# A change to a kernel

A Trainium2 kernel in raw Bass. Each change is traced through the code before it is run; then its result is given, and at the end why.

## The inputs

From the reference program:

~~~python
D_MODEL = 1024
BATCH = 1
SEQ = 512
DEPTH = 2
BLOCK = 128
RET_HEADS = 4
RET_DIM = 128
SB_HEADS = 8
SB_DIM = 64
DIFF_HEADS = 8
DIFF_DIM = 64
REL_BUCKETS = 32
REL_MAX_DIST = 128
D_FF = 2816
CONV_W = 3
ALPHA = (2 * DEPTH) ** 0.25
BETA = (8 * DEPTH) ** -0.25
LN_EPS = 1e-5
ROPE_BASE = 10000.0
RET_W = RET_HEADS * RET_DIM
SB_W = SB_HEADS * SB_DIM
EVEN_IN = 4 * RET_W + 3 * SB_W
EVEN_SPLITS = [RET_W, 2 * RET_W, 3 * RET_W, 4 * RET_W, 4 * RET_W + SB_W, 4 * RET_W + 2 * SB_W]
DIFF_W = DIFF_HEADS * 2 * DIFF_DIM
ODD_IN = 3 * DIFF_W
N_EVEN = (DEPTH + 1) // 2
N_ODD = DEPTH // 2
DEPTH_2 = 1
MEM_LEN = 256
EPS = 1e-6
SSD_INNER = 2 * D_MODEL
SSD_HEAD_DIM = 64
SSD_HEADS = SSD_INNER // SSD_HEAD_DIM
SSD_GROUPS = 4
SSD_HPG = SSD_HEADS // SSD_GROUPS
SSD_STATE = 128
SSD_CONV = 5
SSD_CHUNK = 128
SSD_XBC = SSD_INNER + 2 * SSD_GROUPS * SSD_STATE
ATTN_HEAD_DIM = 64
ATTN_Q_HEADS = D_MODEL // ATTN_HEAD_DIM
ATTN_KV_HEADS = 4
ATTN_WINDOW = 128
ATTN_BLOCK = 128
def setup_inputs(seed=0):
    out = dict(first_inputs(seed))
    for name, value in second_inputs(seed + 1).items():
        if name != "x":
            out[name + "_2"] = value
    return out
def setup_inputs(seed=0):
    import zlib
    import numpy as np
    out = dict(_drawn_inputs(seed))
    spreads = {}
    factors = {'lam_q1': 8.0,
     'lam_q2': 2.918,
     'lam_k2': 4.496,
     'subln_g': 8.0,
     'conv_b': 4.76,
     'norm_mix_g_2': 3.53,
     'conv_b_2': 3.3,
     'ssd_norm_g_2': 5.574,
     'attn_sink_2': 64.0,
     'norm_xattn_g_2': 8.0,
     'norm_mem_g_2': 8.0,
     'norm_ffn_g_2': 4.266,
     'norm_final_g_2': 8.058,
     'd_skip_2': 8.0}
    for name, (base, spread) in spreads.items():
        noise = np.random.default_rng([zlib.crc32(name.encode()), seed]).standard_normal(out[name].shape)
        drawn = base * np.exp(spread * noise) if base else spread * noise
        out[name] = __import__('jax').numpy.asarray(drawn.astype(out[name].dtype))
    for name, factor in factors.items():
        out[name] = (out[name] * factor).astype(out[name].dtype)
    return out
~~~

## The kernel

This version passes the check below. Parts that the changes do not touch are left out, as marked.

~~~python
import math
from contextlib import ExitStack
import numpy as np
import concourse.bass as bass
from concourse import mybir
F32 = mybir.dt.float32
F32R = mybir.dt.float32r
ALU = mybir.AluOpType
ACT = mybir.ActivationFunctionType
AX_X = mybir.AxisListType.X
ds = bass.ds
P = 128
S = 512
# ... lines 14 to 18 left out
RET_H, SB_H, DIFF_H = 4, 8, 8
# ... lines 20 to 25 left out
RING = 4
BLK = 8
DOWN = (8, 8, 6)
STAGES = [
    ("even_in", 28, (8,)), ("even_out", 8, (8,)), ("up0", 44, (8,)), ("down0", 8, DOWN),
    ("odd_in", 24, (8,)), ("odd_out", 8, (8,)), ("up1", 44, (8,)), ("down1", 8, DOWN),
# ... lines 32 to 34 left out
]
# ... lines 36 to 47 stand in the diff
for _name, _n in [
# ... lines 49 to 59 left out
for _name, _n in [("ident", 128), ("ones", 128), ("tri", 128), ("past", 128), ("notpast", 128), ("negones", 128),
                  ("upto", 128), ("onward", 128)]:
    CONST[_name] = N_CONST
    N_CONST += _n
XH, XL = 0, 8
BIG = 16
RES = 60
TMP = 68
N_SLOTS = 76
HALF = 256
# ... lines 70 to 74 left out
        first = n.start if isinstance(n, slice) else n
        for start, count, tensor in self.regions:
# ... lines 77 to 80 left out
    def at(self, first, offset, lo=0, hi=S):
        if isinstance(offset, int):
            return self[:, first + offset, lo:hi]
        start, _, tensor = next(r for r in self.regions if r[0] <= first < r[0] + r[1])
        return tensor[:, ds(offset + (first - start), 1), lo:hi].rearrange("p a n -> p (a n)")
class Units:
    def __init__(self, base, i=0, per=0):
        self.base, self.i, self.per = base, i, per
# ... lines 89 to 101 left out
        self.bank, self.in_bank = bank, n
class Places:
    def __init__(self, first, second):
        self.first, self.second = first, second
# ... lines 106 to 109 left out
        self.ps, self.b = ps, b
# ... lines 111 to 113 left out
class Tiles:
    def __init__(self, base, i=0, per=0):
        self.base, self.i, self.per = base, i, per
    def __add__(self, k):
        return Tiles(self.base + k, self.i, self.per)
    @property
    def bank(self):
        return self.base % 2
    @property
    def in_bank(self):
        return self.i * (self.per // 2) + self.base // 2
def ffn_stage_numbers(stage):
    return {"up0": 0, "down0": 0, "up1": 1, "down1": 1, "ffn_in": 2, "ffn_out": 2}[stage]
def build(nc, dram, out):
    ctx = ExitStack()
    with ctx:
        base = (nc.sbuf_base + 63) // 64 * 64
        ctx.enter_context(nc.sbuf_tensor("arena_room", [P, N_SLOTS * S + 16], F32))
        def place(name, first, n, dtype):
            return first, n, nc.alloc_sbuf_tensor_at(name, [P, n, S], dtype, offset=base + first * S * 4)
        A = Slots(place("big", BIG, RES - BIG, F32), place("res_tmp", RES, N_SLOTS - RES, F32))
        AR = Slots(place("x_split", XH, BIG, F32R), place("big_r", BIG, RES - BIG, F32R))
# ... lines 136 to 141 stand in the diff
        acc = [ctx.enter_context(nc.psum_tensor(f"acc{b}", [P, S], F32)) for b in range(2)]
        ps = ctx.enter_context(nc.psum_tensor("ps", [P, 6, S], F32))
# ... lines 144 to 154 left out
        landed = [sem(f"w_landed{i}") for i in range(RING)]
        hi_done, lo_done, units_used = sem("w_hi_done"), sem("w_lo_done"), sem("w_units_used")
        acc += [PsBank(ps, b) for b in (2, 3)]
        acc_free = [sem(f"acc_free{b}") for b in range(4)]
        s = {}
        SHARED = {
# ... lines 161 to 197 left out
            "mem_log": ("ret_log", RET_H),
# ... lines 199 to 204 stand in the diff
        }
        def ev(name):
            name = SHARED.get(name, (name, 0))[0]
            if name not in s:
                s[name] = sem(name)
            return s[name]
        def nth(name, n):
            return n + SHARED[name][1]
# ... lines 213 to 215 left out
        def repeat(eng, n, body, peel=0):
            if n - peel > 1:
                with eng.Fori(0, n - peel) as i:
                    body(i)
            else:
                for i in range(n - peel):
                    body(i)
            for i in range(n - peel, n):
                body(i)
        def load_unit(sp, u, wait=True):
# ... lines 226 to 230 left out
        def split_hi(act, u):
            if isinstance(u.count, int) and u.count >= N_UNITS:
                return
            act.wait_ge(landed[u.slot], 16 * (u.in_slot + 1))
            if u.base >= RING:
                act.wait_ge(units_used, (u + (-RING)).count + 1)
            act.activation(w_hi[:, u.slot], w_raw[:, u.slot], ACT.Copy).then_inc(hi_done, 1)
        def split_lo(dve, u):
            if isinstance(u.count, int) and u.count >= N_UNITS:
                return
            dve.wait_ge(hi_done, u.count + 1)
            dve.tensor_tensor(w_lo[:, u.slot], w_raw[:, u.slot], w_hi[:, u.slot].bitcast(F32),
                              ALU.subtract).then_inc(lo_done, 1)
        def product_tile(pe, u, t, hi, lo, blocks=(8,), n=S, ready=None):
# ... lines 245 to 261 left out
        def tile_of(stage, j, i=0):
            if stage not in HEAD:
                return Tiles(TB[stage] + j, i, 4)
            if isinstance(i, int) and 4 * i + j < 4:
                return Tiles(TB[stage] + j) if j < 2 else Spare(j, HEAD[stage])
            return Tiles(TB[stage] + j - 2, i, 4)
        def half_tile(pe, u, t, hi, lo, blocks, h, start=True, free=True, done=False, tail=False,
                      ready=None, between=()):
# ... lines 270 to 294 left out
        def tail_pe(pe, stage, hi, lo, blocks, c):
            r, per = TAIL[stage], len(blocks)
            norm = [lambda e: ln_sum_pe(e, c, 0, stage), lambda e: ln_var_pe(e, c, 0)]
            for h in range(2):
                for n in range(KD - r, KD):
                    between = norm[n - (KD - r):][:1] if per == 1 else norm
                    half_tile(pe, Units(UB[stage] + per * n), tail_tile(stage, n, h), hi, lo, blocks, h,
                              done=(h == 1), tail=True, between=between if h == 1 else ())
        def head_pe(pe, stage, hi, lo, ready, c, before):
            norm = [lambda e: ln_sum_pe(e, c, 1, before), lambda e: ln_var_pe(e, c, 1)]
            for h in range(2):
                for j in range(4):
# ... lines 307 to 312 stand in the diff
        def linear_pe(pe, stage, hi, lo, blocks=(8,), n=S, ready=None):
            tiles = dict((a, b) for a, b, _ in STAGES)[stage]
            def body(i, ready=None):
                for j in range(4):
                    product_tile(pe, Units(UB[stage] + j * len(blocks), i, 4 * len(blocks)),
                                 Tiles(TB[stage] + j, i, 4), hi, lo, blocks, n, None if j else ready)
            if ready is None:
                repeat(pe, tiles // 4, body)
            else:
                body(0, ready)
                with pe.Fori(1, tiles // 4) as i:
                    body(i)
        def tile_done(eng, u, units=1):
            eng.wait_ge(units_used, u.count + units)
# ... lines 327 to 335 stand in the diff
        def half(h):
            return slice(HALF * h, HALF * h + HALF)
        def ln_sum_pe(pe, c, h, stage):
# ... lines 339 to 342 left out
            pe.matmul(ps[:, 0, half(h)], ones, A[:, RES + KD - 1, half(h)], start=False, stop=True).then_inc(ev("ln_sum"), 1)
# ... lines 344 to 349 left out
        def ln_square_act(act, c, h):
            n = LN_HALF[c] + h
            for k in range(KD):
                act.wait_ge(ev("ln_centred"), KD * n + k + 1)
                act.activation(A[:, TMP + k, half(h)], A[:, RES + k, half(h)], ACT.Square).then_inc(ev("ln_sq"), 1)
# ... lines 355 to 414 left out
            def scale(h, at=()):
                for k in range(KD):
                    if k == 0:
                        dve.wait_ge(ev("ln_rstd"), LN_HALF[c] + h + 1)
                    ln_scale_dve(dve, c, h, g, k)
                    if k:
                        ln_lo_dve(dve, c, h, b, k - 1)
                    if k in at:
                        at[k]()
                ln_lo_dve(dve, c, h, b, KD - 1)
# ... lines 425 to 476 left out
        def input_dve(dve):
            for k in range(KD):
                dve.wait_ge(ev("x_hi"), k + 1)
                dve.tensor_tensor(AR[:, XL + k], ps[:, k % 6], AR[:, XH + k].bitcast(F32),
                                  ALU.subtract).then_inc(ev("x_lo"), 1)
# ... lines 482 to 487 left out
        def even_in_pe(pe):
            def body(i, ready=None):
                for j in range(4):
                    product_tile(pe, Units(UB["even_in"] + j, i, 4), Tiles(TB["even_in"] + j, i, 4), XH, XL,
# ... lines 492 to 499 stand in the diff
                    u, t = Units(UB["even_in"] + j, i, 4), Tiles(TB["even_in"] + j, i, 4)
                    tile_done(act, u)
                    if 4 * i + j >= 2:
                        act.wait_ge(ev("rot_done"), 4 * i + j - 1)
# ... lines 504 to 527 stand in the diff
                j = n % 2
                u, t = Units(UB["even_in"] + n), Tiles(TB["even_in"] + n)
                dve.wait_ge(ev("rot_swap"), n + 1)
                y, x = A[:, BIG + n], A[:, TMP + j]
                dve.tensor_tensor(y, acc[t.bank][:], A[:, COS], ALU.mult).then_inc(acc_free[t.bank], 1)
# ... lines 533 to 547 stand in the diff
        def packed(h):
            return ps[:, 3 * (h % 2):3 * (h % 2) + 3].rearrange("p b n -> p (b n)")
        def work(h):
            return A[:, TMP + 3 * (h % 2):TMP + 3 * (h % 2) + 3].rearrange("p b n -> p (b n)")
# ... lines 552 to 562 left out
        def ret_sb_pe(pe):
# ... lines 564 to 598 left out
                def add(c, at, lhs, x):
                    n = x.shape[-1]
                    return pe.matmul(z[:, OFF[c] + at:OFF[c] + at + n], lhs, x, start=False, stop=True,
                                     skip_group_check=True)
# ... lines 603 to 609 left out
            def values(t, chunks):
# ... lines 611 to 615 left out
                for c in chunks:
                    for h in (2 * t, 2 * t + 1):
                        mm = pe.matmul(acc[t % 2][sb_half(h), c * P:S],
                                       A[:, SV + t, c * P + 64 * (h % 2):c * P + 64 * (h % 2) + 64],
                                       sb_work(h)[:, OFF[c]:OFF[c] + LEN[c]], start=(c == 0), stop=(c == 3),
                                       skip_group_check=True)
                        if c == 3:
                            mm.then_inc(ev("sb_o"), 1)
            ret_scores(0)
            ret_scores(1)
            stage_evacuated(pe, "even_in")
            for n in range(4):
                if n >= 2:
                    pe.wait_ge(ev("ev_vtok"), nth("ev_vtok", n - 1))
                turn_values(n, acc[n % 2])
            pe.wait_ge(ev("ret_w"), CH)
# ... lines 632 to 666 left out
            def out(h):
                act.wait_ge(ev("ret_o"), h + 1)
                act.activation(ret_out(h), acc[h % 2][:], ACT.Copy).then_inc(ev("ret_o_sb"), 1)
# ... lines 670 to 953 left out
        def down_act(act, stage, c=None, b=None):
# ... lines 955 to 969 left out
            def body(i):
                for j in range(12):
                    split_hi(act, Units(UB[stage] + RING + j, i, 12))
                    if stage == "ffn_out" and j % 3 == 2:
                        n = 4 * i + j // 3
                        if n < KD - 1:
                            evacuated(act, Tiles(TB[stage] + n))
                            square(act, 3, RES, n)
# ... lines 978 to 980 left out
        def down_dve(dve, stage, c=None, g=None, b=None):
# ... lines 982 to 1010 left out
        ROW = 640
        ONEHOT, BIAS_ROW = TMP + 4, TMP + 6
        SCR_BIAS = dram["scratch_bias"]
# ... lines 1014 to 1038 left out
        def lambda_dve(dve):
            dve.wait_ge(ev("lam_exp"), 1)
            dve.tensor_tensor(small[:, 12:13], small[:, 11:12], small[:, 10:11], ALU.subtract).then_inc(ev("lam"), 1)
            dve.wait_ge(ev("lam"), 1)
            dve.tensor_scalar(NEG_LAM, small[:, 12:13], -LAM_INIT, None, ALU.add).then_inc(ev("lam"), 1)
        NEG_LAM = small[:, 13:14]
# ... lines 1045 to 1050 stand in the diff
                    u = Units(UB[stage] + first + j, i, 4)
                    t = tile_of(stage, first + j, i)
                    tile_done(act, u)
                    act.activation(A.at(base, 4 * i + (first + j)), acc[t.bank][:], ACT.Copy,
                                   scale=scale).then_inc(acc_free[t.bank], 1)
                    split_hi(act, u + RING)
            if stage in HEAD and first == 0:
                body(0)
                with act.Fori(1, n) as i:
                    body(i)
            else:
                repeat(act, n, body)
        def splits_dve(dve, stage, n):
            def body(i):
                for j in range(4):
# ... lines 1066 to 1073 stand in the diff
            c = ITEM_STAT + 8 * (it % 3) + k
# ... lines 1075 to 1089 left out
        def product_part(pe, u, t, hi, lo, ks, ready=None):
            if ks[0] == 0:
                pe.wait_ge(acc_free[t.bank], t.in_bank + 1)
# ... lines 1093 to 1480 left out
        DT, DA, ONE_ROWS, R_DIAG = 56, 57, 58, 59
# ... lines 1482 to 1485 left out
        BACK = [(S + P) * c for c in range(CH)]
        LENB = [P * (c + 1) for c in range(CH)]
        FORE = [BACK[c] + LENB[c] for c in range(CH)]
# ... lines 1489 to 1497 left out
        def part(f, b, c):
            rows, at = both(f, c)
# ... lines 1500 to 1506 left out
        def bcdt_pe(pe):
            product_tile(pe, Units(UB["bcdt"]), Tiles(TB["bcdt"]), XH, XL, ready=("h_lo", nth("h_lo", 0)))
            def body(i):
# ... lines 1510 to 1517 stand in the diff
                                      A[0:64, src, c * P:(c + 1) * P], ident[0:64, 0:64])
            mm.then_inc(ev("s_tab_t"), 1)
        def conv5_act(act, t, m, x):
            act.activation(x, acc[t.bank][:], ACT.Identity, bias=col("cb2", m),
                           scale=col("cw2", m + 48)).then_inc(ev("c5_now"), 1)
        def conv5_dve(dve, t, count, m, x):
            a = acc[t.bank]
            dve.wait_ge(ev("c5_now"), count + 1)
            for n, j in enumerate((0, 1, 3, 4)):
                d = j - 2
                o, i = (x[:, 0:S - d], a[:, d:S]) if d > 0 else (x[:, -d:S], a[:, 0:S + d])
                ins = dve.scalar_tensor_tensor(o, i, col("cw2", m + 24 * j), o, ALU.mult, ALU.add)
                if n < 3:
                    ins.then_inc(ev("c5_tap"), 1)
                    dve.wait_ge(ev("c5_tap"), 3 * count + n + 1)
                else:
                    ins.then_inc(acc_free[t.bank], 1)
        def bcdt_act(act):
            u, t = Units(UB["bcdt"]), Tiles(TB["bcdt"])
            tile_done(act, u)
            r = slice(0, 64)
            a = acc[t.bank][r]
# ... lines 1540 to 1552 stand in the diff
                    u = Units(UB["bcdt"] + 1 + j, i, 4)
                    t = Tiles(TB["bcdt"] + 1 + j, i, 4)
                    tile_done(act, u)
                    conv5_act(act, t, 4 * i + j, A.at(BT, 4 * i + j))
                    split_hi(act, u + RING)
            body(0)
            rows = rows_buf(0)
            act.wait_ge(ev("s_rows"), 8)
            for c in range(CH):
                act.activation(A[0:32, R_DIAG, c * P:(c + 1) * P], rows[0:32, FORE[c]:FORE[c] + P], ACT.Copy)
                at = BACK[c] + c * P
                ins = act.activation(A[32:64, R_DIAG, c * P:(c + 1) * P], rows[32:64, at:at + P], ACT.Copy)
            ins.then_inc(ev("s_rdiag"), 1)
            body(1)
            for n in range(2 * CH):
# ... lines 1568 to 1574 stand in the diff
                act.activation(tab[:, 1, :, g], tab_t[:, 0, :, h], ACT.Copy).then_inc(ev("s_tab1"), 1)
        def bcdt_dve(dve):
            u, t = Units(UB["bcdt"]), Tiles(TB["bcdt"])
            r = slice(0, 64)
# ... lines 1579 to 1593 stand in the diff
            def running_sums(c):
                dve.tensor_tensor_scan(rows[0:32, FORE[c]:FORE[c] + LEN[c]], A[0:32, ONE_ROWS, 0:LEN[c]],
                                       A[0:32, DA, c * P:S], 0.0, ALU.mult, ALU.add).then_inc(ev("s_rows"), 1)
# ... lines 1597 to 1603 stand in the diff
                    t = Tiles(TB["bcdt"] + 1 + j, i, 4)
                    conv5_dve(dve, t, 4 * i + j, 4 * i + j, A.at(BT, 4 * i + j))
                    split_lo(dve, u + RING)
                    if i == 0:
# ... lines 1608 to 1614 stand in the diff
                dve.tensor_tensor(tab[:, 0, :, h], tab_t[:, 1, :, h], tab[:, 1, :, g],
                                  ALU.subtract).then_inc(ev("s_tab"), 1)
        def ssd_rows_dma(pool):
            rows = rows_buf(0)
            pool.wait_ge(ev("s_rows"), 8)
            for c in range(CH):
# ... lines 1621 to 1627 stand in the diff
                    for b in range(2):
# ... lines 1629 to 1636 left out
                if 8 <= f < 8 + POOL_LO:
                    k = f - 8
                    pool.wait_ge(ev("s_vhi"), k + 1)
                    pool.tensor_tensor(AR[:, VL + k], A[:, VL + k], AR[:, VH + k].bitcast(F32),
                                       ALU.subtract).then_inc(ev("s_vlo"), 1)
# ... lines 1642 to 1646 left out
        def ssd_pe(pe):
            def heads(f, j, first=False):
# ... lines 1649 to 1655 left out
                for c in range(CH):
                    pe.wait_ge(ev("s_w"), 8 * f + (2 * c + 3))
                    for b in range(2):
                        pe.matmul(o(b, c * P, S), x(b, c), fore(f, b, c), start=(c == 0), stop=False,
                                  skip_group_check=True)
                    for b in range(2):
                        pe.matmul(o(b, 0, LENB[c]), x(b, c), back(f, b, c),
                                  start=False, stop=(c == 3), skip_group_check=True).then_inc(ev("s_pv"), 1)
# ... lines 1664 to 1670 left out
            def c_times_b(g, first):
# ... lines 1672 to 1678 stand in the diff
                    pe.matmul(ps[:, cb_bank(g, c)], A[:, BG, c * P:(c + 1) * P], A.at(CT, g), start=True,
                              stop=True).then_inc(ev("s_cbt"), 1)
            def group(g, first=False):
                for j in range(4):
# ... lines 1683 to 1693 left out
                    mm.then_inc(ev("s_xtt"), 1)
# ... lines 1695 to 1699 left out
        def ssd_act(act):
# ... lines 1701 to 1725 left out
            def group(g, first=False):
                for j in range(4):
# ... lines 1728 to 1740 left out
                    act.activation(x, x, ACT.Silu).then_inc(ev("s_xt"), 1)
                    tile_done(act, ux + 1)
                    act.activation(A[:, VH + f], acc[(tx + 1).bank][:], ACT.Silu).then_inc(acc_free[(tx + 1).bank], 1)
# ... lines 1744 to 1748 left out
                    if j == 1 and not first:
# ... lines 1750 to 1756 stand in the diff
            def exponentials(f, c):
                act.wait_ge(ev("s_cap"), 4 * f + c + 1)
                for b in range(2):
                    for k, w in ((0, fore(f, b, c)), (1, back(f, b, c))):
                        head = 2 * f + b + 32 * k
                        ins = act.activation(w, w, ACT.Exp, bias=tab[:, 0, c, head:head + 1])
                    ins.then_inc(ev("s_e"), 1)
# ... lines 1764 to 1767 left out
            squares(GROUPS - 1)
# ... lines 1769 to 1775 stand in the diff
                dve.wait_ge(ev(row_in(f, c)), 32 * (f // 2 + 1 if c < 2 else f + 1))
                rows, at = both(f, c)
                x = rows[:, :, at + c * P:at + c * P + 2 * P].rearrange("p b (k n) -> p b k n", k=2)
# ... lines 1779 to 1786 left out
            def out(f, j):
                v = A.at(VL, f)
                dve.wait_ge(ev("s_pv"), 8 * f + 4 * CH)
                dve.wait_ge(ev("s_xt"), f + 1)
                dve.scalar_tensor_tensor(v, A[:, XT + j % 2], col("dskip", f), ps[:, j % 2], ALU.mult,
                                         ALU.add).then_inc(ev("s_v0"), 1)
                dve.wait_ge(ev("s_v0"), f + 1)
                dve.tensor_tensor(v, v, A.at(VH, f), ALU.mult).then_inc(ev("s_v"), 1)
# ... lines 1795 to 2326 left out
            def body(i, ready=None):
                for j in range(4):
                    product_tile(pe, Units(UB["ffn_in"] + j, i, 4), Tiles(TB["ffn_in"] + j, i, 4), XH, XL,
                                 ready=None if j else ready)
                    if ready is not None and j == 0:
                        rms_pe(pe, 2)
# ... lines 2333 to 2336 left out
            def body(i):
                for q in range(2):
                    gate, _, _, prod = pair_work(q)
                    u, t = Units(UB["ffn_in"] + 2 * q, i, 4), Tiles(TB["ffn_in"] + 2 * q, i, 4)
                    split_hi(act, u + RING)
                    evacuated(act, t)
                    act.activation(gate, gate, ACT.Silu).then_inc(ev("silu"), 1)
                    split_hi(act, u + (1 + RING))
                    act.wait_ge(ev("prod"), 44 + 2 * i + q + 1)
                    act.activation(AR.at(GH, 2 * i + q), prod, ACT.Copy).then_inc(ev("g_hi"), 1)
# ... lines 2347 to 2392 left out
        dve_stages = [
# ... lines 2394 to 2400 stand in the diff
            bcdt_dve, ssd_dve, lambda e: gated_dve(e, "br_ssd", 0, (8, 8)),
# ... lines 2402 to 2407 left out
        def _(sp):
# ... lines 2409 to 2480 left out
    parts, at = [], 0
# ... lines 2482 to 2493 left out
def pairs(w, axis=-1):
# ... lines 2495 to 2505 left out
    at = np.cumsum([0, 2048, 2048, 1024, 64, 1024, 256, 256, 1024, 1024]).tolist()
# ... lines 2507 to 2509 left out
        gate, branch = unit_stack(gate, (8,)), unit_stack(branch, blocks)
# ... lines 2511 to 2615 left out
~~~

## The check

Each version is built for the chip and then run in the instruction-level simulator with its race detector on. The run must end, and the outputs must be finite and agree with the reference within bounds. A version can fail by a data race, a semaphore race, a deadlock, NaN or inf, wrong values, a read of memory that it has not written, or a refusal by the build. The simulator fills memory that was never written with NaN and refuses most reads of bytes that still belong to an earlier tile. The race detector takes semaphore waits and drains, with what follows from them, as order. Queue order serves between TensorE's matmuls and transposes, except in the row-tile case below; on another engine it does not order a compute instruction's write after an earlier compute instruction's read, whatever the distance. It also counts as data races, when nothing orders them, two engines on one PSUM bank and 32-partition quadrant, reads included; two matmuls from different row tiles of one tiling mode into one bank and quadrant; and two Pool instructions in which different Q7 cores both read or both write the same 16 partitions, the cores being counted from each operand's start partition. A wait on an engine's compute instruction covers its earlier compute instructions. Most reads of SBUF or PSUM bytes last written under another tensor's name are refused, padding included.

## Change 1, to the kernel above

~~~diff
--- before.py
+++ after.py
@@ -36,12 +36,14 @@
 UNITS = {"br_ssd": 24}
 TAIL = {"even_out": 4, "down0": 1, "odd_out": 4}
 HEAD = {"up0": 0, "odd_in": 1, "up1": 2}
+ST_FIRST, ST_PAIRS = 8, {"even_in": 10, "odd_in": 8}
+ST_BASE = {"even_in": 0, "odd_in": 10}
 UB, TB = {}, {}
 _u = _t = 0
 for _name, _tiles, _blocks in STAGES:
     UB[_name], TB[_name] = _u, _t
     _u += UNITS.get(_name, _tiles * len(_blocks or ()))
-    _t += _tiles + TAIL.get(_name, 0) - 2 * (_name in HEAD)
+    _t += _tiles + TAIL.get(_name, 0) - 2 * (_name in HEAD) - ST_PAIRS.get(_name, 0)
 N_UNITS = _u
 PAR = {}
 N_PAR = 0
@@ -136,6 +138,8 @@
         w_raw = ctx.enter_context(nc.sbuf_tensor("w_raw", [P, RING, BLK * P], F32))
         w_hi = ctx.enter_context(nc.sbuf_tensor("w_hi", [P, RING, BLK * P], F32R))
         w_lo = ctx.enter_context(nc.sbuf_tensor("w_lo", [P, RING, BLK * P], F32R))
+        w_sum = nc.alloc_sbuf_tensor_at("w_sum", [P, RING, BLK * P], F32,
+                                        offset=base + (N_SLOTS * S + 16 + 2 * RING * BLK * P) * 4)
         par = ctx.enter_context(nc.sbuf_tensor("par", [P, N_PAR], F32))
         const = ctx.enter_context(nc.sbuf_tensor("const", [P, N_CONST], F32))
         small = ctx.enter_context(nc.sbuf_tensor("small", [P, 128], F32))
@@ -199,6 +203,19 @@
             "mem_rstd": ("ret_rstd", RET_H),
             "mem_n": ("ret_n", RET_H),
             "mem_hi": ("sb_abs", SB_H),
+            "s_abs": ("sb_abs_first", SB_H),
+            "s_exp": ("sb_exp_first", SB_H),
+            "s_log": ("sb_log_first", SB_H),
+            "s_logdt": ("sb_log", SB_H),
+            "s_a": ("sb_a_first", SB_H),
+            "s_tab1": ("sb_exp", SB_H),
+            "s_rdiag": ("sb_abs", 2 * SB_H),
+            "s_ones": ("sb_sp", SB_H),
+            "s_da": ("ret_w", 16),
+            "s_dt": ("sb_neg", 2 * SB_H),
+            "s_tab": ("sb_softplus", 2 * SB_H),
+            "s_tab_t": ("sb_o", SB_H),
+            "s_xtt": ("sb_z", 2 * SB_H),
             "mem_lo": ("ret_y", RET_H),
             "kv_out": ("x_saved", 16),
             "kv_back": ("mem_in", 16),
@@ -307,6 +324,10 @@
                     half_tile(pe, Units(UB[stage] + j), tile_of(stage, j), hi, lo, (8,), h, start=(h == 0), free=(h == 0),
                               done=(h == 1), ready=None if j else (ready[0], ready[1] + KD * h),
                               between=norm[j:j + 1] if h == 0 else ())
+            if stage in ST_PAIRS:
+                for j in range(4, ST_FIRST):
+                    product_tile(pe, Units(UB[stage] + j), tile_of(stage, j - 4, 1), hi, lo)
+                return
             with pe.Fori(1, dict((a, b) for a, b, _ in STAGES)[stage] // 4) as i:
                 for j in range(4):
                     product_tile(pe, Units(UB[stage] + j, i, 4), tile_of(stage, j, i), hi, lo)
@@ -327,9 +348,221 @@
         def evacuated(eng, t):
             eng.wait_ge(acc_free[t.bank], t.in_bank + 2)
         def stage_evacuated(eng, stage):
-            tiles = dict((a, b) for a, b, _ in STAGES)[stage] - 2 * (stage in HEAD)
+            tiles = dict((a, b) for a, b, _ in STAGES)[stage] - 2 * (stage in HEAD) - ST_PAIRS.get(stage, 0)
             for k in (2, 1):
                 evacuated(eng, Tiles(TB[stage] + tiles - k))
+            if stage in ST_PAIRS:
+                eng.wait_ge(ev("st_add"), 3 * (ST_BASE[stage] + ST_PAIRS[stage]))
+        QW = 4 * P
+        T_HI = {"even_in": BIG + 28, "odd_in": BIG + 24}
+        T_LO = {stage: first + 8 for stage, first in T_HI.items()}
+        ST_SNAP = {"even_in": (RES + 6, RES + 7, TMP + 2), "odd_in": (TMP, TMP + 1, TMP + 2)}
+        ST_IN = ((XH, XL, 0, 0), (0, None), (1, None), (XH, XL, 4, 1), (2, None), (XH, XL, 4, 0), (3, None))
+        def st_unit(stage, p):
+            return Units(UB[stage] + ST_FIRST + 2 * p)
+        def st_tile(stage, p):
+            return Tiles(TB[stage] + ST_FIRST - 2 * (stage in HEAD) + p)
+        def st_form(w, n):
+            return w[:, n % 8 // 2, QW * (n % 2):QW * (n % 2) + QW]
+        def st_raw(stage, p, row, column):
+            return w_raw[:, (st_unit(stage, p) + row).slot, QW * column:QW * column + QW]
+        def st_landed(eng, stage, p, row):
+            u = st_unit(stage, p) + row
+            eng.wait_ge(landed[u.slot], 16 * (u.in_slot + 1))
+        def st_multiplied(eng, stage, n):
+            p, f = divmod(n, 7)
+            if f == 6:
+                tile_done(eng, st_unit(stage, p), 2)
+            else:
+                eng.wait_ge(ev("st_used"), 6 * (ST_BASE[stage] + p) + f + 1)
+        def st_place_free(eng, stage, n):
+            if n < 8:
+                tile_done(eng, Units(UB[stage] + ST_FIRST - RING + n // 2))
+            else:
+                st_multiplied(eng, stage, n - 8)
+        def st_last_form(stage, v):
+            return max(n for n in range(7 * ST_PAIRS[stage]) if n % 8 // 2 == v)
+        def st_banks(t):
+            return acc[t.bank][:, 0:HALF], ps[:, 4, 0:HALF], ps[:, 5, 0:HALF]
+        def st_snap(stage, p, n):
+            return A[:, ST_SNAP[stage][n], HALF * (p % 2):HALF * (p % 2) + HALF]
+        def st_x(stage, f, lo, k):
+            where = ST_IN[f]
+            if len(where) == 2:
+                first = (T_LO if lo else T_HI)[stage] + 2 * where[0]
+                return AR[:, first + k // 2, HALF * (k % 2):HALF * (k % 2) + HALF]
+            return AR[:, where[lo] + where[2] + k, HALF * where[3]:HALF * where[3] + HALF]
+        def strassen_pe(pe, stage):
+            for p in range(ST_PAIRS[stage]):
+                g, u, t = ST_BASE[stage] + p, st_unit(stage, p), st_tile(stage, p)
+                a, b, c = st_banks(t)
+                pe.wait_ge(acc_free[t.bank], t.in_bank + 1)
+                for f, to in enumerate((a, b, a, b, a, c, a)):
+                    if f == 6:
+                        pe.wait_ge(lo_done, u.count + 2)
+                        pe.wait_ge(ev("st_add"), 3 * g + 2)
+                    else:
+                        pe.wait_ge(ev("st_lo"), 6 * g + f + 1)
+                    if 2 <= f <= 4:
+                        pe.wait_ge(ev("st_snap"), 3 * g + f - 1)
+                    if p and f in (1, 5):
+                        pe.wait_ge(ev("st_add"), 3 * g - (2 if f == 1 else 0))
+                    if p == 0 and len(ST_IN[f]) == 2:
+                        pe.wait_ge(ev("t_lo"), 4 * (stage == "odd_in") + ST_IN[f][0] + 1)
+                    wh, wl = st_form(w_hi, 7 * p + f), st_form(w_lo, 7 * p + f)
+                    for k in range(4):
+                        cols = slice(k * P, k * P + P)
+                        for n, (w, lo) in enumerate(((wh, 0), (wh, 1), (wl, 0))):
+                            mm = pe.matmul(to, w[:, cols], st_x(stage, f, lo, k), start=(f in (0, 1, 5) and k == n == 0),
+                                           stop=(k == 3 and n == 2 and f in (3, 5, 6)), skip_group_check=True)
+                    if f == 6:
+                        mm.then_inc(units_used, 2)
+                    else:
+                        mm.then_inc(ev("st_used"), 1)
+        def st_hi(act, stage, p, f):
+            n, g = 7 * p + f, ST_BASE[stage] + p
+            st_place_free(act, stage, n)
+            if f in (0, 5, 6):
+                st_landed(act, stage, p, f // 6)
+                x = st_raw(stage, p, f // 6, f // 5)
+            else:
+                act.wait_ge(ev("st_sum"), 4 * g + f)
+                x = st_form(w_sum, n)
+            ins = act.activation(st_form(w_hi, n), x, ACT.Copy)
+            if f == 6:
+                ins.then_inc(hi_done, 2)
+            else:
+                ins.then_inc(ev("st_hi"), 1)
+        def st_sum(dve, stage, p, f):
+            n, g = 7 * p + f, ST_BASE[stage] + p
+            st_place_free(dve, stage, n)
+            if f == 1:
+                st_landed(dve, stage, p, 0)
+                st_landed(dve, stage, p, 1)
+                x, y, op = st_raw(stage, p, 1, 0), st_raw(stage, p, 1, 1), ALU.add
+            elif f == 2:
+                dve.wait_ge(ev("st_sum"), 4 * g + 1)
+                x, y, op = st_form(w_sum, n - 1), st_raw(stage, p, 0, 0), ALU.subtract
+            elif f == 3:
+                dve.wait_ge(ev("st_sum"), 4 * g + 2)
+                x, y, op = st_raw(stage, p, 0, 1), st_form(w_sum, n - 1), ALU.subtract
+            else:
+                x, y, op = st_raw(stage, p, 0, 0), st_raw(stage, p, 1, 0), ALU.subtract
+            dve.tensor_tensor(st_form(w_sum, n), x, y, op).then_inc(ev("st_sum"), 1)
+        def st_lo(dve, stage, p, f):
+            n, g = 7 * p + f, ST_BASE[stage] + p
+            if f == 6:
+                dve.wait_ge(hi_done, st_unit(stage, p).count + 2)
+            else:
+                dve.wait_ge(ev("st_hi"), 6 * g + f + 1)
+            x = st_raw(stage, p, f // 6, f // 5) if f in (0, 5, 6) else st_form(w_sum, n)
+            ins = dve.tensor_tensor(st_form(w_lo, n), x, st_form(w_hi, n).bitcast(F32), ALU.subtract)
+            if f == 6:
+                ins.then_inc(lo_done, 2)
+            else:
+                ins.then_inc(ev("st_lo"), 1)
+        def strassen_act(act, stage, out, scale=None, finish=None):
+            pairs = ST_PAIRS[stage]
+            for p in range(pairs):
+                g, u, t = ST_BASE[stage] + p, st_unit(stage, p), st_tile(stage, p)
+                a, b, c = st_banks(t)
+                by = scale(p) if scale else 1.0
+                after = 0
+                for f in range(7):
+                    if p + 1 < pairs:
+                        st_hi(act, stage, p + 1, f)
+                    if f < 3:
+                        act.wait_ge(ev("st_used"), 6 * g + f + 1)
+                        if f == 0 and p >= 2:
+                            act.wait_ge(ev("st_add"), 3 * (g - 2) + 3)
+                        act.activation(st_snap(stage, p, f), (a, b, a)[f], ACT.Copy, scale=by).then_inc(ev("st_snap"), 1)
+                    if f == 6:
+                        tile_done(act, u, 2)
+                        act.activation(out(p, 1, 0), a, ACT.Copy, scale=by).then_inc(acc_free[t.bank], 1)
+                    while p + 1 == pairs and after < RING and st_last_form(stage, after) <= 7 * p + f:
+                        st_multiplied(act, stage, st_last_form(stage, after))
+                        split_hi(act, st_unit(stage, pairs) + after)
+                        after += 1
+                if finish:
+                    finish(p)
+        def strassen_dve(dve, stage, out, scale=None):
+            pairs = ST_PAIRS[stage]
+            for p in range(pairs):
+                g, t = ST_BASE[stage] + p, st_tile(stage, p)
+                a, b, c = st_banks(t)
+                by = scale(p) if scale else 1.0
+                after = 0
+                def add(n):
+                    dve.wait_ge(ev("st_used"), 6 * g + 4 + n)
+                    dve.wait_ge(ev("st_snap"), 3 * g + 3 - (n == 1))
+                    to, x = out(p, n == 1, n < 2), (b, a, c)[n]
+                    snap = st_snap(stage, p, (2, 1, 0)[n])
+                    if by == 1.0:
+                        ins = dve.tensor_tensor(to, x, snap, ALU.add)
+                    else:
+                        ins = dve.scalar_tensor_tensor(to, x, by, snap, ALU.mult, ALU.add)
+                    ins.then_inc(ev("st_add"), 1)
+                if p + 1 < pairs:
+                    q = p + 1
+                    st_lo(dve, stage, q, 0)
+                    st_sum(dve, stage, q, 1)
+                    st_sum(dve, stage, q, 2)
+                    st_lo(dve, stage, q, 1)
+                    st_sum(dve, stage, q, 3)
+                    st_lo(dve, stage, q, 2)
+                    st_sum(dve, stage, q, 4)
+                    add(0)
+                    st_lo(dve, stage, q, 3)
+                    add(1)
+                    st_lo(dve, stage, q, 4)
+                    st_lo(dve, stage, q, 5)
+                    add(2)
+                    st_lo(dve, stage, q, 6)
+                else:
+                    for n in range(3):
+                        add(n)
+                        split_lo(dve, st_unit(stage, pairs) + n)
+                    split_lo(dve, st_unit(stage, pairs) + 3)
+        def t_form(stage, n):
+            first = T_LO[stage] + 2 * n
+            return A[:, first:first + 2].rearrange("p s (h n) -> p (s h) n", h=2)
+        def t_input(hi, rows, tokens):
+            return AR[:, hi + 4 * rows:hi + 4 * rows + 4, HALF * tokens:HALF * tokens + HALF].bitcast(F32)
+        def t_step(dve, stage, n):
+            done = 8 * (stage == "odd_in")
+            def whole(to, rows, tokens):
+                dve.tensor_tensor(t_form(stage, to), t_input(XH, rows, tokens), t_input(XL, rows, tokens),
+                                  ALU.add).then_inc(ev("t_sum"), 1)
+            def less(to, x, y):
+                dve.wait_ge(ev("t_sum"), done + n)
+                dve.tensor_tensor(t_form(stage, to), t_form(stage, x), t_form(stage, y),
+                                  ALU.subtract).then_inc(ev("t_sum"), 1)
+            if n == 0:
+                whole(0, 0, 1)
+            elif n == 1:
+                whole(1, 1, 1)
+            elif n == 2:
+                less(2, 1, 0)
+            elif n == 3:
+                whole(3, 0, 0)
+            elif n == 4:
+                less(0, 0, 3)
+            elif n == 5:
+                less(1, 1, 0)
+            elif n == 6:
+                whole(3, 1, 0)
+            else:
+                less(3, 3, 1)
+        T_READY = (5, 6, 3, 8)
+        def t_hi(act, stage, n):
+            act.wait_ge(ev("t_sum"), 8 * (stage == "odd_in") + T_READY[n])
+            at = T_HI[stage] + 2 * n, T_LO[stage] + 2 * n
+            act.activation(AR[:, at[0]:at[0] + 2], A[:, at[1]:at[1] + 2], ACT.Copy).then_inc(ev("t_hi"), 1)
+        def t_lo(dve, stage, n):
+            dve.wait_ge(ev("t_hi"), 4 * (stage == "odd_in") + n + 1)
+            at = T_HI[stage] + 2 * n, T_LO[stage] + 2 * n
+            dve.tensor_tensor(AR[:, at[1]:at[1] + 2], A[:, at[1]:at[1] + 2], AR[:, at[0]:at[0] + 2].bitcast(F32),
+                              ALU.subtract).then_inc(ev("t_lo"), 1)
         LN_HALF = (0, 2, 4, 6)
         LN_TAIL = (4, 1, 4, 0)
         LN_SUMS = (0, 10, 17, 27)
@@ -492,8 +725,8 @@
                                  ready=None if j else ready)
             body(0, ("x_lo", 0))
             bias_pe(pe)
-            with pe.Fori(1, 7) as i:
-                body(i)
+            body(1)
+            strassen_pe(pe, "even_in")
         def even_in_act(act):
             def rotary(i):
                 for j in range(4):
@@ -504,24 +737,26 @@
                     x = A[:, TMP + j % 2]
                     act.activation(x[0:64], acc[t.bank][64:P], ACT.Copy)
                     act.activation(x[64:P], acc[t.bank][0:64], ACT.Copy).then_inc(ev("rot_swap"), 1)
-                    split_hi(act, u + RING)
+                    if i == 0:
+                        split_hi(act, u + RING)
+                        continue
+                    for f in (2 * j, 2 * j + 1)[:2 - j // 3]:
+                        st_hi(act, "even_in", 0, f)
+                    t_hi(act, "even_in", j)
             rotary(0)
             bias_act(act)
             rotary(1)
-            def rest(first, n, func, scale=1.0):
-                def body(i):
-                    for j in range(4):
-                        u = Units(UB["even_in"] + first + j, i, 4)
-                        t = Tiles(TB["even_in"] + first + j, i, 4)
-                        tile_done(act, u)
-                        act.activation(A.at(BIG, 4 * i + (first + j)), acc[t.bank][:], func,
-                                       scale=scale).then_inc(acc_free[t.bank], 1)
-                        split_hi(act, u + RING)
-                repeat(act, n, body)
-            rest(8, 1, ACT.Copy)
-            rest(12, 1, ACT.Silu)
-            rest(16, 1, ACT.Copy, 0.125)
-            rest(20, 2, ACT.Copy)
+            def gate(p):
+                if p in (2, 3):
+                    act.wait_ge(ev("st_add"), 3 * (ST_BASE["even_in"] + p) + 3)
+                    for m in range(2):
+                        x = A[:, BIG + ST_FIRST + 2 * p + m]
+                        act.activation(x, x, ACT.Silu).then_inc(ev("ret_gate"), 1)
+            strassen_act(act, "even_in", even_out_at, even_scale, gate)
+        def even_out_at(p, m, half):
+            return A[:, BIG + ST_FIRST + 2 * p + m, HALF * half:HALF * half + HALF]
+        def even_scale(p):
+            return 0.125 if p in (4, 5) else 1.0
         def even_in_dve(dve):
             dve.wait_ge(ev("tables_in"), 16)
             for n in range(8):
@@ -533,15 +768,33 @@
                 dve.tensor_tensor(x, x, A[:, SIN], ALU.mult).then_inc(ev("rot_sin"), 1)
                 dve.wait_ge(ev("rot_sin"), n + 1)
                 dve.tensor_tensor(y, y, x, ALU.add).then_inc(ev("rot_done"), 1)
-                split_lo(dve, u + RING)
+                if n < 4:
+                    split_lo(dve, u + RING)
+                    for m in (2 * n, 2 * n + 1):
+                        t_step(dve, "even_in", m)
+                if n == 4:
+                    st_lo(dve, "even_in", 0, 0)
+                    st_sum(dve, "even_in", 0, 1)
+                if n == 5:
+                    t_lo(dve, "even_in", 0)
+                    st_sum(dve, "even_in", 0, 2)
+                    st_lo(dve, "even_in", 0, 1)
+                    st_sum(dve, "even_in", 0, 3)
+                if n == 6:
+                    t_lo(dve, "even_in", 1)
+                    st_sum(dve, "even_in", 0, 4)
+                    st_lo(dve, "even_in", 0, 2)
+                    st_lo(dve, "even_in", 0, 3)
+                if n == 7:
+                    t_lo(dve, "even_in", 2)
+                    for f in (4, 5, 6):
+                        st_lo(dve, "even_in", 0, f)
+                    t_lo(dve, "even_in", 3)
                 if n == 1:
                     lambda_products_dve(dve)
                 if n == 6:
                     lambda_dve(dve)
-            def body(i):
-                for j in range(4):
-                    split_lo(dve, Units(UB["even_in"] + 8 + j + RING, i, 4))
-            repeat(dve, 5, body)
+            strassen_dve(dve, "even_in", even_out_at, even_scale)
         V_TILES = [RV, RV + 1, RV + 2, RV + 3, SV, SV + 1, SV + 2, SV + 3]
         OFF = [0, 512, 1024, 896]
         LEN = [S - c * P for c in range(CH)]
@@ -1045,6 +1298,7 @@
         DQ, DK, DV, DS, DYH, DYL, DBIAS = BIG, BIG + 8, BIG + 16, BIG + 24, BIG + 28, BIG + 36, RES
         def odd_in_pe(pe):
             head_pe(pe, "odd_in", XH, XL, ("x_lo", x_los["odd_in"]), 1, "down0")
+            strassen_pe(pe, "odd_in")
         def copy_tiles_act(act, stage, first, n, base, scale=1.0):
             def body(i):
                 for j in range(4):
@@ -1066,8 +1320,40 @@
                     split_lo(dve, Units(UB[stage] + j + RING, i, 4))
             repeat(dve, n, body)
         def odd_in_act(act):
-            copy_tiles_act(act, "odd_in", 0, 2, DQ, 0.125)
-            copy_tiles_act(act, "odd_in", 8, 4, DQ)
+            for n in range(ST_FIRST):
+                u, t = Units(UB["odd_in"] + n), tile_of("odd_in", n % 4, n // 4)
+                tile_done(act, u)
+                act.activation(A[:, DQ + n], acc[t.bank][:], ACT.Copy, scale=0.125).then_inc(acc_free[t.bank], 1)
+                if n < 4:
+                    split_hi(act, u + RING)
+                    continue
+                j = n - 4
+                for f in (2 * j, 2 * j + 1)[:2 - j // 3]:
+                    st_hi(act, "odd_in", 0, f)
+                t_hi(act, "odd_in", j)
+            strassen_act(act, "odd_in", odd_out_at)
+        def odd_out_at(p, m, half):
+            return A[:, DQ + ST_FIRST + 2 * p + m, HALF * half:HALF * half + HALF]
+        def odd_in_dve(dve):
+            for j in range(4):
+                split_lo(dve, Units(UB["odd_in"] + j + RING))
+                for m in (2 * j, 2 * j + 1):
+                    t_step(dve, "odd_in", m)
+            st_lo(dve, "odd_in", 0, 0)
+            st_sum(dve, "odd_in", 0, 1)
+            t_lo(dve, "odd_in", 0)
+            st_sum(dve, "odd_in", 0, 2)
+            st_lo(dve, "odd_in", 0, 1)
+            st_sum(dve, "odd_in", 0, 3)
+            t_lo(dve, "odd_in", 1)
+            st_sum(dve, "odd_in", 0, 4)
+            st_lo(dve, "odd_in", 0, 2)
+            st_lo(dve, "odd_in", 0, 3)
+            t_lo(dve, "odd_in", 2)
+            for f in (4, 5, 6):
+                st_lo(dve, "odd_in", 0, f)
+            t_lo(dve, "odd_in", 3)
+            strassen_dve(dve, "odd_in", odd_out_at)
         N_ITEMS = DIFF_H * CH
         ITEM_STAT = 16
         def d_stat(it, k, n=1):
@@ -1510,8 +1796,8 @@
                 for j in range(4):
                     product_tile(pe, Units(UB["bcdt"] + 1 + j, i, 4), Tiles(TB["bcdt"] + 1 + j, i, 4), XH, XL)
             repeat(pe, 2, body)
-            pe.wait_ge(ev("s_rdiag"), 1)
-            pe.wait_ge(ev("s_logdt"), 1)
+            pe.wait_ge(ev("s_rdiag"), nth("s_rdiag", 1))
+            pe.wait_ge(ev("s_logdt"), nth("s_logdt", 1))
             for k, src in enumerate((R_DIAG, DT)):
                 for c in range(CH):
                     mm = pe.transpose(ps[:, 4, 256 * k + 64 * c:256 * k + 64 * c + 64],
@@ -1540,13 +1826,13 @@
             d = A[r, DT]
             act.wait_ge(ev("x_saved"), 16)
             act.activation(d, a, ACT.Abs, bias=par[r, PAR["dtb"]:PAR["dtb"] + 1]).then_inc(ev("s_abs"), 1)
-            act.wait_ge(ev("s_abs"), 1)
+            act.wait_ge(ev("s_abs"), nth("s_abs", 1))
             act.activation(d, d, ACT.Exp, scale=-1.0).then_inc(ev("s_exp"), 1)
-            act.wait_ge(ev("s_exp"), 1)
+            act.wait_ge(ev("s_exp"), nth("s_exp", 1))
             act.activation(d, d, ACT.Ln, bias=1.0).then_inc(ev("s_log"), 1)
             act.activation(small[r, 40:41], par[r, PAR["alog"]:PAR["alog"] + 1], ACT.Exp).then_inc(ev("s_a"), 1)
             split_hi(act, u + RING)
-            act.wait_ge(ev("s_da"), 1)
+            act.wait_ge(ev("s_da"), nth("s_da", 1))
             act.activation(d, d, ACT.Ln).then_inc(ev("s_logdt"), 1)
             def body(i):
                 for j in range(4):
@@ -1568,7 +1854,7 @@
                 evacuated(act, Tiles(TB["bcdt"] + 1 + n))
                 act.activation(A[:, BT + n], A[:, BT + n], ACT.Silu).then_inc(ev("s_bc"), 1)
             table_of_exp_and_ln(act)
-            act.wait_ge(ev("s_tab_t"), 1)
+            act.wait_ge(ev("s_tab_t"), nth("s_tab_t", 1))
             tab_t = ps[:, 4].rearrange("p (k c h) -> p k c h", k=2, c=CH)
             for k in range(2):
                 h, g = slice(32 * k, 32 * k + 32), slice(32 - 32 * k, 64 - 32 * k)
@@ -1579,15 +1865,15 @@
             a, d, e = acc[t.bank][r], A[r, DT], A[r, DA]
             dve.wait_ge(ev("x_saved"), 16)
             dve.memset(A[r, ONE_ROWS], 1.0).then_inc(ev("s_ones"), 1)
-            dve.wait_ge(ev("s_log"), 1)
+            dve.wait_ge(ev("s_log"), nth("s_log", 1))
             dve.tensor_scalar(e, a, par[r, PAR["dtb"]:PAR["dtb"] + 1], 0.0, ALU.add,
                               ALU.max).then_inc(acc_free[t.bank], 1)
             evacuated(dve, t)
             dve.tensor_tensor(d, d, e, ALU.add).then_inc(ev("s_dt"), 1)
-            dve.wait_ge(ev("s_dt"), 1)
-            dve.wait_ge(ev("s_a"), 1)
+            dve.wait_ge(ev("s_dt"), nth("s_dt", 1))
+            dve.wait_ge(ev("s_a"), nth("s_a", 1))
             dve.tensor_scalar(e, d, small[r, 40:41], -1.0, ALU.mult, ALU.mult).then_inc(ev("s_dt"), 1)
-            dve.wait_ge(ev("s_dt"), 2)
+            dve.wait_ge(ev("s_dt"), nth("s_dt", 2))
             dve.tensor_scalar(d, d, 2.0 ** -64, None, ALU.max).then_inc(ev("s_da"), 1)
             split_lo(dve, u + RING)
             rows = rows_buf(0)
@@ -1597,7 +1883,7 @@
                 n = LENB[c]
                 dve.tensor_tensor_scan(rows[32:64, BACK[c]:BACK[c] + n][:, ::-1], A[32:64, ONE_ROWS, 0:n],
                                        A[32:64, DA, 0:n][:, ::-1], 0.0, ALU.mult, ALU.add).then_inc(ev("s_rows"), 1)
-            dve.wait_ge(ev("s_ones"), 1)
+            dve.wait_ge(ev("s_ones"), nth("s_ones", 1))
             def body(i):
                 for j in range(4):
                     u = Units(UB["bcdt"] + 1 + j, i, 4)
@@ -1608,7 +1894,7 @@
                         running_sums(j)
             body(0)
             body(1)
-            dve.wait_ge(ev("s_tab1"), 2)
+            dve.wait_ge(ev("s_tab1"), nth("s_tab1", 2))
             tab_t = ps[:, 4].rearrange("p (k c h) -> p k c h", k=2, c=CH)
             for k in range(2):
                 h, g = slice(32 * k, 32 * k + 32), slice(32 - 32 * k, 64 - 32 * k)
@@ -1621,7 +1907,7 @@
                 for r, at, n in ((slice(0, 32), FORE[c], LEN[c]), (slice(32, 64), BACK[c], LENB[c])):
                     pool.dma_start(SCR_ROWS[:, at:at + n], rows[r, at:at + n]).then_inc(ev("s_rows_out"), 16)
             pool.wait_ge(ev("s_rows_out"), 2 * CH * 16)
-            pool.wait_ge(ev("s_rdiag"), 1)
+            pool.wait_ge(ev("s_rdiag"), nth("s_rdiag", 1))
             for f in range(SSD_TILES):
                 for c in range(CH):
                     before = f - 1 if c < 2 else f
@@ -1672,7 +1958,7 @@
                 pe.wait_ge(ev("s_bg"), g + 1)
                 if first:
                     pe.wait_ge(ev("s_bc"), 2 * CH)
-                    pe.wait_ge(ev("s_tab"), 2)
+                    pe.wait_ge(ev("s_tab"), nth("s_tab", 2))
                 for c in range(CH):
                     if c == 3 and not first:
                         pe.wait_ge(ev("s_v0"), 4 * g - 1)
@@ -1750,7 +2036,7 @@
                         rstd(g - 1)
                     exponentials(f, 0)
                     exponentials(f, 1)
-                    act.wait_ge(ev("s_xtt"), f + 1)
+                    act.wait_ge(ev("s_xtt"), nth("s_xtt", f + 1))
                     act.activation(A[:, XTOK + j % 2], ps[:, 2], ACT.Copy).then_inc(ev("s_xtok"), 1)
                     split_hi(act, ux + 1 + RING)
                     exponentials(f, 2)
@@ -1769,7 +2055,7 @@
             rstd(GROUPS - 1)
             highs(GROUPS - 1)
         def ssd_dve(dve):
-            dve.wait_ge(ev("s_tab"), 2)
+            dve.wait_ge(ev("s_tab"), nth("s_tab", 2))
             dve.memset(small[:, 41:42], 0.0).then_inc(ev("s_pv"), 2 * CH)
             dve.memset(small[:, 42:43], 0.0).then_inc(ev("s_w"), 1)
             def cap(f, head, c):
@@ -2394,7 +2680,7 @@
             input_dve, even_in_dve, ret_sb_dve,
             lambda e: mixer_out_dve(e, "even_out", 0, "ln1_g0", "ln1_b0"),
             lambda e: conv_up_dve(e, "up0"), lambda e: down_dve(e, "down0", 1, "ln2_g0", "ln2_b0"),
-            lambda e: splits_dve(e, "odd_in", 6), diff_dve,
+            odd_in_dve, diff_dve,
             lambda e: mixer_out_dve(e, "odd_out", 2, "ln1_g1", "ln1_b1"),
             lambda e: conv_up_dve(e, "up1"), lambda e: down_dve(e, "down1", 3),
             lambda e: norms_dve(e, "ln2_g1", "mix_g"),
~~~

### Trace

1. The hunks, in the diff's order.
 - `ST_FIRST, ST_PAIRS, ST_BASE` and `_t`: tile numbering shrinks by 10 in `even_in` and 8 in `odd_in`.
 - `w_sum`: a second F32 name placed at a fixed offset in SBUF.
 - `SHARED`: thirteen `s_*` semaphores move onto older ones.
 - `head_pe`: `odd_in` does units 4..7 and returns.
 - `stage_evacuated` and the Strassen helpers: `st_*` and `t_*` semaphores, `ps` banks 4 and 5, `w_hi`/`w_lo`/`w_sum` half slots, big slots `T_HI`/`T_LO`, snapshots.
 - `even_in_pe/act/dve`, `odd_in_pe/act` and a new `odd_in_dve`: the callers.
 - `bcdt_*`, `ssd_*`, `ssd_rows_dma`: waits go through `nth`.
 - `dve_stages`: `odd_in_dve` replaces `splits_dve`.

2. Tile counts. `even_in` has 28-10 = 18 entries: 8 plain tiles and 10 pairs. `odd_in` has 24-2-8 = 14: two accumulator head tiles, four plain tiles and eight pairs. `st_tile` for `odd_in` starts at TB+8-2 = TB+6, directly after those six. Both reductions are even, so the bank parity of later stages is unchanged. This closes.

3. Units. Listing the stages gives UB of `odd_in` = 28+8+44+24 = 104, a multiple of 4. Pairs begin at unit 8 or 112, so their raw slots alternate 0,1 and 2,3. `mm.then_inc(units_used, 2)` matches the two units of a pair. `hi_done` and `lo_done` also rise by 2 at form 6, and `st_lo` waits for `count + 2`. The counts agree.

4. Where does `w_sum` lie? Its offset is `base + (N_SLOTS * S + 16 + 2 * RING * BLK * P) * 4`. `arena_room` takes `N_SLOTS * S + 16` floats, then `w_raw` and `w_hi` take RING*BLK*P floats each, so with an aligned base `w_sum` lies exactly on `w_lo`. `st_form(w_sum, n)` and `st_form(w_lo, n)` are therefore the same bytes. Does a read meet the wrong name? `st_sum` writes under `w_sum`; `st_hi`, the next sum and `st_lo` read `w_sum`; `st_lo` then writes `w_lo`, which TensorE reads. Name order holds provided each sum's last reader precedes the `st_lo` of that form.

5. Reuse of a half slot across trips. Form n uses slot `n % 8 // 2`, half `n % 2`. For n<8, `st_place_free` waits for unit 4+n//2, which held slot n//2. For n=8 it waits for form 0 through `st_used`, and for n=69 it waits for form 61. At the stage end, `even_in` gives `st_last_form` = 65, 67, 69, 63 for slots 0..3, and `split_hi` follows `st_multiplied` for each. `odd_in` gives 49, 51, 53, 55. This closes.

6. Can the tail deadlock? In `odd_in` pair 7, ACT at f=4 runs `split_hi` of unit 130, which needs unit 126 used, that is form 6 of pair 7. TensorE's form 6 waits for `lo_done`, made one pair earlier, and for `st_add` 3g+2. VectorE's adds 0 and 1 need snapshots (ACT f<3) and `st_used`, plus `split_lo` of unit 128, whose `split_hi` came at f=0. No cycle.

7. PSUM order. Form 1 opens bank 4 and, for p>0, waits for `st_add` 3g-2, which is add(0) of the previous pair. Form 5 opens bank 5 after `st_add` 3g, the previous add(2). Form 2 resumes `a` after snapshot 0, form 3 resumes `b` after snapshot 1, form 4 resumes `a` after snapshot 2. Form 6 waits for add(1), which reads `a`. Bank readers and TensorE are separated here.

8. Input forms. `t_step` n=4 reads form 3 in `less(0, 0, 3)`, and n=6 overwrites form 3. Step n=5 between them waits for `t_sum` `done + 5`, which counts n=4. That VectorE write after a VectorE read is ordered by a wait.

9. The same question for the weight sums. In `strassen_dve` the sequence is
 `st_sum(dve, stage, q, 1)`, `st_sum(dve, stage, q, 2)`, `st_lo(dve, stage, q, 1)`.
 For f=2, `st_sum` reads `st_form(w_sum, n - 1)`, the place of form 1. The next VectorE instruction, `st_lo` f=1, writes `st_form(w_lo, n)` with n of form 1. By step 4 these are the same bytes.

10. Is there a wait between that read and that write? `st_lo` f=1 waits for `ev("st_hi")`, `6 * g + f + 1` = 6g+2. The increment comes from ACT's `st_hi` f=1, which waits for `ev("st_sum")` at `4 * g + f` = 4g+1: sum 1 only. Sum 2 raises the semaphore to 4g+2. Nothing ACT has done by f=1 required that value, so `st_hi` reaching 6g+2 proves sum 1 complete and says nothing of sum 2. The first wait for 4g+2 on VectorE is in `st_sum` f=3, after `st_lo` f=1.

11. Numbers for the first occurrence, pair 0 of `even_in`, g=0. At n=4 VectorE runs lo 0 and sum 1, taking `st_sum` to 1. ACT in `rotary(1)` j=0 runs hi 0 and hi 1, taking `st_hi` to 2 after `st_sum` 1. At n=5 VectorE runs sum 2, which reads form 1 (slot 0, second half), then lo 1 with wait `st_hi` >= 2, already possible, writing slot 0, second half. The interposed `t_lo` stands before sum 2 and does not help.

12. Does queue order on VectorE serve? The check says that, away from TensorE, queue order does not order a write after an earlier read, whatever the distance. The Trainium skill's VectorE page likewise warns that its per-op DRAIN is not a data-visibility fence between instructions, though its measured case is a read after a write. The kernel itself waits for `s_dt` 2 between a read of `d` into `e` and the rewrite of `d`. The suspicion stands as a race.

13. It recurs: sum 3 reads form 2, and `st_lo` f=2 follows on `st_hi` 6g+3, whose ACT source waits for `st_sum` 4g+2 rather than 4g+3. `odd_in_dve` has the same sum 2, lo 1 adjacency.

14. The `SHARED` moves. `s_da` at 16 on `ret_w` agrees with four heads of four chunks, if each chunk increments once. `s_rdiag` at `2 * SB_H` on `sb_abs` assumes that `mem_hi` has run by then. The lines that settle the other final counts are left out, so no finding rests on them.

15. Weighing. Counts, slot reuse, PSUM banks and tail order close. The unordered pair in steps 9 to 11 is in straight-line code, occurs in the first stage, on every pair, and depends on no unseen line beyond the alias visible in the offset. A semaphore count mismatch in `bcdt` would come much later. The forecast is that the race detector reports VectorE's write of `w_lo` form 1 against its own earlier read of `w_sum` form 1.

Verdict before the run: it fails with a data race (chance of passing: 10 in 100).

### Result

The version failed with a data race.

~~~text
RaceCondition: Single-core race (core 0)
READ(big_49) without proper synchronization with prior op WRITE(big_49) which is Activation instruction #78, but this READ is only synchronized with Activation instructions through #76.
Prior Instruction I-16534 : ACT Activation wait:S[w_units_used]>=14 out=[dt.float32@big_49_set+6656:[[22528, 128], [1, 256]]] in=[dt.float32@acc0_set:[[512, 128], [1, 256]], 0, 1, 0] func=ActivationFunctionType.Copy  update:S[acc_free0]++1
Current Instruction I-16537 : ACT Activation out=[dt.float32@big_49_set+6656:[[22528, 128], [1, 512]]] in=[dt.float32@big_49_set+6656:[[22528, 128], [1, 512]], 0, 1, 0] func=ActivationFunctionType.Silu  update:S[ret_gate]++1
~~~

## Trying a fix

The message sets two Activation instructions against each other: I-16534 copies `acc0` into 256 columns at 6656 of `big_49`; I-16537, Silu, reads all 512. Offset 6656 is slot 13 of that region, `out(2, 1, 0)`; `w_units_used` >= 14 is pair 2's form 6. The added `gate` waits only for `st_add` 9, VectorE's three quarters. The fourth is ACT's own copy, which raises `acc_free0`, and nothing waits for that. The repair must wait for this copy: `evacuated` on pair p's tile does, in both gated pairs. The same slip of trusting one engine's order stands in `st_lo`: forms 1 and 2 overwrite, under `w_lo`, the sum that the preceding `st_sum` read. The message does not report it; a wait for that sum closes it.

~~~diff
--- before.py
+++ after.py
@@ -456,4 +456,6 @@
             else:
                 dve.wait_ge(ev("st_hi"), 6 * g + f + 1)
+                if f in (1, 2):
+                    dve.wait_ge(ev("st_sum"), 4 * g + f + 1)
             x = st_raw(stage, p, f // 6, f // 5) if f in (0, 5, 6) else st_form(w_sum, n)
             ins = dve.tensor_tensor(st_form(w_lo, n), x, st_form(w_hi, n).bitcast(F32), ALU.subtract)
@@ -750,4 +752,5 @@
                 if p in (2, 3):
                     act.wait_ge(ev("st_add"), 3 * (ST_BASE["even_in"] + p) + 3)
+                    evacuated(act, st_tile("even_in", p))
                     for m in range(2):
                         x = A[:, BIG + ST_FIRST + 2 * p + m]
~~~

Pair 2 is tile 10, bank 0, `in_bank` 5, so ACT waits for `acc_free0` 7, the value its copy produces. Pair 3 does the same in bank 1. The `st_sum` waits ask for sums already issued ahead of each `st_lo` in all three callers, so no cycle arises. No semaphore count changes. The remaining risk is a fault hidden later: the shared semaphore counts and the snapshot slots rest partly on left-out lines. Chance of passing: 77 in 100.

The patched version failed with a data race.

~~~text
PsumBankConflict: PSUM bank conflict (core 0): PE WRITE(ps) and the earlier DVE READ(ps) both use PSUM bank 7, partitions 0-31, and nothing orders them: the earlier instruction is DVE instruction #202 and engine PE is only synchronized with DVE instructions through #200. Two engines may not access one 2048-byte PSUM bank within the same 32-partition quadrant at the same time, reads included and whether or not their bytes overlap (here partitions 0-127 on DVE and 0-127 on PE): the bank is one single-ported RAM per partition and the hardware does not arbitrate. On trn2 the NEFF runs to completion and NRT reports TRAINIUM_NC_ERROR_TYPE_PSUM_COLLISION (NRT_EXEC_COMPLETED_WITH_ERR, code 1004), a colliding read can return corrupted data and a colliding Activation or DVE write is mostly dropped; measured for every pairing of a PE write, an Activation read or write and a DVE read or write in one block, clean across quadrants and across banks. Order the two with a semaphore wait, or put them on different banks. (neuron-cc's scheduler fences such pairs, in a pass concourse does not run; Tile s
~~~

### A second try, on top of the first

The `big_49` message is gone; a PSUM fault that it hid now shows. Bank 7 is `ps` bank 5, as `acc0` and `acc1` hold banks 0 and 1, so the read is VectorE's `add(2)` of `c`. Inside a stage, form 5 waits for it; after the last pair nothing in `strassen_pe` does. Form 6 there waits for `st_add` 3g+2, which ends at `add(1)`. The last pair's order is `add(1)`, `split_lo`, `add(2)`, which fits 200 and 202. Next, `ret_scores(1)` stands before `stage_evacuated(pe, "even_in")` and likely writes `packed(1)`, `ps` banks 3 to 5. The change made bank 5 an output of `even_in` and left that order. The repair must make TensorE wait for the last `add(2)`. Put at the end of `strassen_pe`, one wait serves `odd_in` too, whose successor is left out.

~~~diff
--- before.py
+++ after.py
@@ -420,4 +420,5 @@
                     else:
                         mm.then_inc(ev("st_used"), 1)
+            pe.wait_ge(ev("st_add"), 3 * (ST_BASE[stage] + ST_PAIRS[stage]))
         def st_hi(act, stage, p, f):
             n, g = 7 * p + f, ST_BASE[stage] + p
~~~

The wait asks for `st_add` 30 after `even_in` and 54 after `odd_in`, exactly the adds made by then. It cannot close a cycle: every form is already issued, and the two `split_lo` calls before the last `add(2)` need only units loaded into slots used earlier. All later TensorE writes to `ps` then follow every Strassen read. What remains is a further hidden fault, in `odd_in`'s entry banks or the shared `s_*` counts, which rest on left-out lines. Chance of passing: 77 in 100.

The patched version passed the check.

The pass confirms that both reported faults are cured. TensorE's wait probably orders more than needed: it also holds back `ret_scores(0)`, which, if it writes only `packed(0)`, stays in `ps` banks 0 to 2. A wait just before `ret_scores(1)` would be narrower. That bank use and `odd_in`'s successor were guesses at left-out lines. "nothing waits for that" is false: TensorE does, two pairs later. No run tested the `st_lo` waits alone; the patched version was not run on a chip.

## Why change 1 failed

By the check, only waits and drains order ACT's read after its own write, and two engines in one PSUM bank and quadrant. Before the change, one Silu filled each gate tile from PSUM, and no pair add read bank 5.

On a chip the outcome is unclear: the VectorE page reports stale same-engine reads, for ScalarE only an accumulator output used as the next `scale`, and says one intervening DVE op removes it; here the m = 0 Silu stands between. Not run.

The trace in hindsight. The forecast of a failure by data race was right, but by a wrong cause: the trace blamed VectorE's `w_sum` read and `w_lo` write, while the reported pair is two ACT instructions.

Step 15 is false: "the race detector reports VectorE's write of `w_lo` form 1". The first message arises at pair 2's form 6, which can only follow pair 0's `st_lo` of form 1, so the detector had let that write pass. Step 12's "The suspicion stands as a race" is therefore not borne out by this check; the printed lines do not show why. The patched version adds waits there, so its pass settles nothing about those lines, and nothing about a chip.

No step traced `gate`. Step 15's claim that the PSUM banks close went too far: step 7 stops before the end of the stage, where TensorE has waited only for `st_add` 3g+2.

The recounted unit, slot and semaphore numbers of steps 2 to 8 hold. Step 14 rested on left-out lines; the pass settles that doubt for the check.

To carry over. When a change makes an in-place pass over a tile that several instructions fill in parts, list the writer of each part and check that the reader waits for each, its own engine's ACT write included. When it gives a stage a new PSUM bank, check each engine's last access to that bank, reads included, against another engine's first access to it in the next stage too.
